# A change to a kernel

A Trainium2 kernel in raw Bass. Each change is traced through the code before it is run; then its result is given, and at the end why.

## The inputs

From the reference program:

~~~python
D_MODEL = 1024
BATCH = 1
SEQ = 1024
DEPTH = 1
GRID_W = 64
CTX_LEN = 256
HEAD_DIM = 64
DIFF_HEADS = 4
DIFF_V_DIM = 2 * HEAD_DIM
GQA_HEADS = 8
GQA_KV_HEADS = 2
MIX_WIDTH = DIFF_HEADS * DIFF_V_DIM + GQA_HEADS * HEAD_DIM
IN_SIZES = (DIFF_HEADS * 2 * HEAD_DIM, DIFF_HEADS * 2 * HEAD_DIM, DIFF_HEADS * DIFF_V_DIM,
            GQA_HEADS * HEAD_DIM, GQA_KV_HEADS * HEAD_DIM, GQA_KV_HEADS * HEAD_DIM)
IN_WIDTH = sum(IN_SIZES)
ROPE_THETA = 10000.0
Q_BLOCK = 128
N_EXPERTS = 64
N_GROUPS = 8
TOPK_GROUPS = 4
TOP_K = 8
EXPERT_DIM = 256
SHARED_DIM = 256
ROUTED_SCALE = 2.5
EXPERT_BLOCK = 256
N_MOD = 6
EPS = 1e-6
kernel_name = "hybrid_diffattn_gqa_moe_dit_block"
_drawn_inputs = setup_inputs
def setup_inputs(seed: int = 0) -> dict:
    key = jax.random.key(seed)
    ks = jax.random.split(key, 32)
    f32 = jnp.float32
    def nrm(k, shape, scale):
        return jax.random.normal(k, shape, f32) * scale
    def gain(k, shape):
        return 1.0 + 0.1 * jax.random.normal(k, shape, f32)
    L, D = DEPTH, D_MODEL
    return {
        "x": nrm(ks[0], (BATCH, SEQ, D), 1.0),
        "c": nrm(ks[1], (BATCH, D), 1.0),
        "ctx": nrm(ks[2], (BATCH, CTX_LEN, D), 1.0),
        "c_ctx": nrm(ks[3], (D,), 1.0),
        "w_mod": nrm(ks[4], (L, D, N_MOD * D), D ** -0.5),
        "b_mod": nrm(ks[5], (L, N_MOD * D), 0.02),
        "g_pre_mix": gain(ks[6], (L, D)),
        "g_post_mix": gain(ks[7], (L, D)),
        "w_in": nrm(ks[8], (L, D, IN_WIDTH), D ** -0.5),
        "q_norm_g": gain(ks[9], (L, HEAD_DIM)),
        "k_norm_g": gain(ks[10], (L, HEAD_DIM)),
        "lambda_q1": nrm(ks[11], (L, HEAD_DIM), 0.1),
        "lambda_k1": nrm(ks[12], (L, HEAD_DIM), 0.1),
        "lambda_q2": nrm(ks[13], (L, HEAD_DIM), 0.1),
        "lambda_k2": nrm(ks[14], (L, HEAD_DIM), 0.1),
        "subln_g": gain(ks[15], (L, DIFF_V_DIM)),
        "w_out": nrm(ks[16], (L, MIX_WIDTH, D), MIX_WIDTH ** -0.5),
        "g_pre_ffn": gain(ks[17], (L, D)),
        "g_post_ffn": gain(ks[18], (L, D)),
        "w_router": nrm(ks[19], (L, D, N_EXPERTS), D ** -0.5),
        "router_bias": nrm(ks[20], (L, N_EXPERTS), 0.01),
        "w_exp_gate": nrm(ks[21], (L, N_EXPERTS, D, EXPERT_DIM), D ** -0.5),
        "w_exp_up": nrm(ks[22], (L, N_EXPERTS, D, EXPERT_DIM), D ** -0.5),
        "w_exp_down": nrm(ks[23], (L, N_EXPERTS, EXPERT_DIM, D), EXPERT_DIM ** -0.5),
        "w_sh_gate": nrm(ks[24], (L, D, SHARED_DIM), D ** -0.5),
        "w_sh_up": nrm(ks[25], (L, D, SHARED_DIM), D ** -0.5),
        "w_sh_down": nrm(ks[26], (L, SHARED_DIM, D), SHARED_DIM ** -0.5),
    }
def setup_inputs(seed=0):
    import zlib
    import numpy as np
    out = dict(_drawn_inputs(seed))
    spreads = {}
    factors = {}
    for name, (base, spread) in spreads.items():
        noise = np.random.default_rng([zlib.crc32(name.encode()), seed]).standard_normal(out[name].shape)
        drawn = base * np.exp(spread * noise) if base else spread * noise
        out[name] = __import__('jax').numpy.asarray(drawn.astype(out[name].dtype))
    for name, factor in factors.items():
        out[name] = (out[name] * factor).astype(out[name].dtype)
    return out
~~~

## The kernel

This version passes the check below. Parts that the changes do not touch are left out, as marked.

~~~python
import math
from contextlib import ExitStack
import numpy as np
import concourse.bass as bass
from concourse import mybir
F32 = mybir.dt.float32
BF16 = mybir.dt.bfloat16
I32 = mybir.dt.int32
U32 = mybir.dt.uint32
ALU = mybir.AluOpType
ACT = mybir.ActivationFunctionType
AX = mybir.AxisListType
P = 128
D = 1024
KD = D // P
SEQ, CTX = 1024, 256
# ... lines 17 to 19 left out
HD = 64
DH, GH, GKV = 4, 8, 2
NP = 8
NH = 2 * NP
# ... lines 24 to 27 left out
E, FE = 64, 256
NG, TOPG, TOPK = 8, 4, 8
# ... lines 30 to 35 left out
NBLK = SEQ * TOPK // P + E
WS = 4
NPC = 6
SCALE = HD ** -0.5
# ... lines 40 to 42 left out
    def sb(self, st, name, shape, dt=F32):
        return st.enter_context(self.nc.sbuf_tensor(name, shape, dt))
    def pb(self, st, name, shape, dt=F32):
        return st.enter_context(self.nc.psum_tensor(name, shape, dt))
    def sem(self, st, name):
        return st.enter_context(self.nc.semaphore(name))
def chain(eng, s, start=0):
    n = [0]
    def step(ins):
        n[0] += 1
        ins.then_inc(s, 1)
        eng.wait_ge(s, start + n[0])
    step.n = n
    return step
A1, B1, A1C, B1C, A2, B2, G1, G2 = range(8)
def modulation(b, a, ident, rows, nlam, mhalf, w_in, s_win):
    nc = b.nc
    SL, SW = 2, 512
    NS = 6 * D // SW
    with ExitStack() as ph:
# ... lines 63 to 93 left out
        def _(sp):
# ... lines 95 to 99 left out
            with sp.Fori(1, NS // SL) as i:
                for u in range(SL):
                    sp.wait_ge(s_prod, i * SL + (u - SL + 1))
                    sp.dma_start(ring[:, u], wm[:, :, ds(i * (SL * SW) + u * SW, SW)]).then_inc(s_slab[u], 16)
            sp.dma_start(w_in[:], a["w_in"][0].rearrange("(k p) n -> p k n", p=P)).then_inc(s_win, 16)
        @block.scalar
        def _(act):
            act.dma_start(ident[:], a["k_ident"]).then_inc(s_small, 16)
            act.dma_start(sel[:], a["k_select"]).then_inc(s_small, 16)
            act.dma_start(brow[:], a["b_mod"].broadcast_to([2, 6 * D])).then_inc(s_small, 16)
            for j, g in enumerate(("g_pre_mix", "g_post_mix", "g_pre_ffn", "g_post_ffn")):
                act.dma_start(grow[:, j], a[g].broadcast_to([2, D])).then_inc(s_small, 16)
# ... lines 112 to 114 left out
            act.activation(sg[:], cs[:], ACT.Exp, scale=-1.0).then_inc(s_exp, 1)
            act.wait_ge(s_lam, 1)
            act.activation(lamt[:, 2:4], lamt[:, 0:2], ACT.Exp).then_inc(s_exp, 1)
            for n in range(1, 16, 2):
                act.wait_ge(s_bc, n + 1)
                r, h = divmod(n, 2)
                act.activation(rows[:, r, h * 512:(h + 1) * 512], ps[:, n % 8], ACT.Copy).then_inc(s_out, 1)
        @block.vector
        def _(dve):
# ... lines 124 to 132 left out
            nc.vector.tensor_reduce(lamt[:, 0:2], lamj[:], AX.X, ALU.add).then_inc(s_lam, 1)
# ... lines 134 to 137 left out
            with dve.Fori(0, NS // SL) as i:
                for u in range(SL):
                    dve.wait_ge(s_prod, i * SL + u + 1)
                    at = i * (SL * SW) + u * SW
                    nc.vector.tensor_tensor(mflat[:, ds(at, SW)], ps[0:2, u], brow[:, ds(at, SW)], ALU.add).then_inc(s_row, 1)
# ... lines 143 to 173 left out
def projections(b, a, ident, rows, mhalf, w_in, s_win, kT, vv, qT_d):
    nc = b.nc
    TURNS = KT_N // 2
    with ExitStack() as ph:
# ... lines 178 to 217 left out
        def _(sp):
# ... lines 219 to 223 left out
            def turn(i, last):
                if not last:
                    for u in range(2):
                        sp.wait_ge(s_T, i * NGR + (HG[u] + 2))
                        sp.dma_start(xt[u][:], xa[ds(i * (2 * P) + (2 + u) * P, P), :]).then_inc(s_x[u], 16)
                for u in range(2):
                    if not last:
                        sp.wait_ge(s_rope, i * 2 + (u + 1))
                        sp.dma_start(rt[u][:], rope[ds(i * (2 * P) + (2 + u) * P, P)]).then_inc(s_rt[u], 16)
# ... lines 233 to 240 left out
        def _(act):
            def square(i, u):
# ... lines 243 to 245 left out
                act.activation(junk[:], xt[u][:], ACT.Square, scale=D ** -0.5, accum_out=ssq[:, u, 0:1]).then_inc(s_sq, 1)
            def out_h(i, u):
                for g in range(2):
                    act.wait_ge(s_T, i * NGR + (HG[u] + g + 1))
                    act.activation(hT[u][:, 4 * g:4 * g + 4], psT[:, (HG[u] + g) % 3].rearrange("p (k n) -> p k n", k=4),
                                   ACT.Copy).then_inc(s_Te, 1)
# ... lines 252 to 268 left out
            def out_qk(i, u):
                for g, (cols, kind, at) in enumerate(QKG):
# ... lines 271 to 280 left out
                    act.activation(dst, src, ACT.Copy).then_inc(s_Te, 1)
            def turn(i, last):
# ... lines 283 to 301 left out
        def _(pool):
            def rstd_h(i, u, own):
                pool.wait_ge(s_sq, i * 2 + (u + 1))
                nc.gpsimd.tensor_tensor(ssq[:, u, 1:2], ssq[:, u, 0:1], mhalf[:, 16:17], ALU.add).then_inc(s_pool, 1)
                pool.wait_ge(s_pool, own)
                nc.gpsimd.tensor_tensor(ssq[:, u, 1:2], ssq[:, u, 1:2], mhalf[:, 0:1], ALU.pow).then_inc(s_rh, 1)
            def rstd_heads(i, u, own):
                pool.wait_ge(s_hv, i * 2 + (u + 1))
                nc.gpsimd.tensor_tensor(hss[:, 16:26], hss[:, 0:10], mhalf[:, 16:26], ALU.add).then_inc(s_pool, 1)
                pool.wait_ge(s_pool, own)
                nc.gpsimd.tensor_tensor(hss[:, 16:26], hss[:, 16:26], mhalf[:, 0:10], ALU.pow).then_inc(s_rr, 1)
            def turn(i, last):
# ... lines 314 to 324 left out
        def _(dve):
            STEPS = 2 * (1 + 6 + 1)
            def make_h(step, u, i):
# ... lines 328 to 331 left out
                nc.vector.tensor_tensor(xt[u][:], xt[u][:], rows[:, rb], ALU.add).then_inc(s_h, 1)
            def rotary(step, u, i):
# ... lines 334 to 361 left out
                nc.vector.tensor_tensor(t1[:], t1[:], t2[:], ALU.add).then_inc(s_rope, 1)
            def turn(i, last, base):
# ... lines 364 to 379 left out
        def _(pe):
# ... lines 381 to 410 left out
            def turn(i):
# ... lines 412 to 420 left out
def attention(b, a, ident, nlam, mhalf, kT, vv, qT_d, o_d):
    nc = b.nc
    CW = [(0, 512), (512, 512), (1024, 256)]
    with ExitStack() as ph:
# ... lines 425 to 470 left out
        def _(pool):
            pool.sem_inc(s_obfree, 1)
            with pool.Fori(0, NT) as i:
# ... lines 474 to 478 left out
                pool.sem_inc(s_carry, 1)
                pool.dma_start(o_d[ds(i * P, P), :], ob[:]).then_inc(s_od, 16)
                pool.wait_ge(s_od, i * 16 + 16)
                pool.sem_inc(s_obfree, 1)
        @block.scalar
        def _(act):
            act.sem_inc(s_exp, 3)
            with act.Fori(0, NT) as i:
                def exps(k):
                    act.wait_ge(s_nb, i * NH + (k + 1))
                    for j, (o, w) in enumerate(CW):
                        act.activation(pr[:, k % 2, o:o + w], psS[:, j, 0:w], ACT.Exp, bias=nb[:, k % 4:k % 4 + 1],
                                       scale=SCALE, accum_out=sm[:, k % 4, j:j + 1]).then_inc(s_exp, 1)
                exps(0)
                for k in range(NH):
                    for j in (0, 2):
                        o, w = CW[j]
                        act.wait_ge(s_tp, i * C3 + (3 * k + j + 1))
                        act.activation(pT[:, k % 2, o // P:(o + w) // P], psP[:, j, 0:w].rearrange("p (t n) -> p t n", n=P),
                                       ACT.Copy).then_inc(s_pta, 1)
# ... lines 499 to 501 left out
        def _(dve):
            dve.sem_inc(s_of, 2)
            dve.wait_ge(s_g, 16)
            first = chain(dve, s_dve)
            first(nc.vector.tensor_scalar_mul(sg[:], sg[:], 1.0 - LAM_INIT))
            STEPS = NH * 3 + DH * (2 + 3) + GH * 2
            with dve.Fori(0, NT) as i:
# ... lines 509 to 518 left out
                def finish(k):
# ... lines 520 to 527 left out
                    elif p < DH:
                        step(nc.vector.tensor_tensor(rs[:, 2:3], r, nlam[:], ALU.mult))
                        dve.wait_ge(s_of, i * NH + (k + 2))
                        nc.vector.scalar_tensor_tensor(o2[:], psO[:, k % 2, 0:DIFF_V], rs[:, 2:3], o1[:], ALU.mult, ALU.add).then_inc(s_of, 1)
                        dve.wait_ge(s_of, i * NH + (k + 3))
                        nc.vector.tensor_tensor_reduce(out=oj[:], in0=o2[:], in1=o2[:], scale=1.0 / DIFF_V, scalar=EPS,
                                                       op0=ALU.mult, op1=ALU.add, accum_out=rs[:, 3:4]).then_inc(s_ov, 1)
# ... lines 535 to 537 left out
                    else:
                        j = p - DH
                        at = 512 + (j + 4 * h) * HD
                        nc.vector.tensor_scalar_mul(ob[:, at:at + HD], psO[:, k % 2, 0:HD], r).then_inc(s_of, 1)
# ... lines 542 to 588 left out
def output_and_router(b, a, ident, rows, mhalf, x1, entry, mask, o_d, h2_d, y_d):
    nc = b.nc
    TURNS = NT // 2
    with ExitStack() as ph:
# ... lines 593 to 604 left out
        yb = [b.sb(ph, f"y_shared{u}", [P, D]) for u in range(2)]
        aT = b.sb(ph, "act_T", [P, 2, P])
# ... lines 607 to 615 left out
        psY = b.pb(ph, "ps_y", [P, 4, 512])
        psR = b.pb(ph, "ps_r", [P, 512])
        psG = b.pb(ph, "ps_g", [P, 512])
        S = {n: b.sem(ph, "r_" + n) for n in (
            "weights", "T", "Te", "proj", "sqP", "rs1", "x1", "sqX", "rs2", "h2", "logit", "expR", "gu", "expG",
            "act", "down", "yout", "routed", "h2_stored", "y_stored", "dve", "pool", "hold", "carry")}
# ... lines 622 to 628 left out
        def _(sp):
# ... lines 630 to 632 left out
            with sp.Fori(0, TURNS - 1) as i:
                for u in range(2):
                    sp.wait_ge(S["T"], i * GR + (GO[u] + 2))
                    sp.dma_start(ot[u][:], o_d[ds(i * (2 * P) + (2 + u) * P, P), :]).then_inc(s_o[u], 16)
                    sp.wait_ge(S["x1"], i * 2 + (u + 1))
                    sp.dma_start(xr[u][:], a["tokens"][ds(i * (2 * P) + (CTX + (2 + u) * P), P), :]).then_inc(s_xr[u], 16)
        @block.gpsimd
        def _(pool):
            with pool.Fori(0, TURNS) as i:
                for u in range(2):
                    m = ms[:, u]
                    pool.wait_ge(S["sqP"], i * 4 + (2 * u + 2))
                    nc.gpsimd.tensor_tensor(m[:, 2:3], m[:, 0:1], m[:, 1:2], ALU.add).then_inc(S["pool"], 1)
                    pool.wait_ge(S["pool"], i * 6 + (3 * u + 1))
                    nc.gpsimd.tensor_tensor(m[:, 3:4], m[:, 2:3], mhalf[:, 16:17], ALU.add).then_inc(S["pool"], 1)
# ... lines 648 to 650 left out
                    nc.gpsimd.tensor_tensor(m[:, 6:7], m[:, 5:6], mhalf[:, 16:17], ALU.add).then_inc(S["pool"], 1)
# ... lines 652 to 654 left out
                    pool.sem_inc(S["carry"], 1)
                    pool.dma_start(h2_d[ds(i * (2 * P) + u * P, P), :], h2[u][:]).then_inc(S["h2_stored"], 16)
                for u in range(2):
                    pool.wait_ge(S["yout"], i * 2 + (u + 3))
                    pool.sem_inc(S["carry"], 1)
                    pool.dma_start(y_d[ds(i * (2 * P) + u * P, P), :], yb[u][:]).then_inc(S["y_stored"], 16)
                pool.wait_ge(S["h2_stored"], i * 32 + 32)
                pool.wait_ge(S["y_stored"], i * 32 + 32)
                pool.sem_inc(S["hold"], 1)
        @block.scalar
        def _(act):
# ... lines 666 to 670 left out
            act.dma_start(bias[:], a["router_bias"].broadcast_to([P, E])).then_inc(S["weights"], 16)
            act.sem_inc(S["Te"], 2)
            act.sem_inc(S["yout"], 2)
            act.sem_inc(S["expR"], 1)
            with act.Fori(0, TURNS) as i:
                def out_T(dst, n, w=4):
                    act.wait_ge(S["T"], i * GR + (n + 1))
                    act.activation(dst, psT[:, n % 2, 0:w * P].rearrange("p (k n) -> p k n", n=P), ACT.Copy).then_inc(S["Te"], 1)
                def squares(u):
# ... lines 680 to 685 left out
                    act.activation(junk[:], x1[:, ds(i * 2 + u, 1)].rearrange("p o n -> p (o n)"), ACT.Square,
                                   scale=D ** -0.5, accum_out=ms[:, u, 5:6]).then_inc(S["sqX"], 1)
                    act.wait_ge(S["sqX"], i * 2 + (u + 1))
                def exps(u):
                    act.wait_ge(S["logit"], i * 2 + (u + 1))
                    act.activation(sc[:, u], psR[:, 0:E], ACT.Exp, scale=-1.0).then_inc(S["expR"], 1)
                    act.wait_ge(S["gu"], i * 2 + (u + 1))
                    act.activation(ga[u][:], psG[:, 0:FE], ACT.Exp, scale=-1.0).then_inc(S["expG"], 1)
                def y_out(u):
                    for h in range(2):
                        act.wait_ge(S["down"], i * 4 + (2 * u + h + 1))
# ... lines 697 to 709 left out
                for u in range(2):
                    out_T(aT[:], GA[u], 2)
# ... lines 712 to 715 left out
        def _(dve):
            STEPS = 2 * (2 + 3 + 23)
            dve.sem_inc(S["hold"], 1)
            dve.sem_inc(S["act"], 1)
            dve.wait_ge(S["weights"], NW * 16)
            with dve.Fori(0, TURNS) as i:
                step = chain(dve, S["dve"], i * STEPS)
                def residual(u):
                    X = x1[:, ds(i * 2 + u, 1)].rearrange("p o n -> p (o n)")
                    dve.wait_ge(s_xr[u], i * 16 + 16)
                    dve.wait_ge(S["rs1"], i * 2 + (u + 1))
                    Y = psY[:, 2 * u:2 * u + 2].rearrange("p b n -> p (b n)")
                    step(nc.vector.scalar_tensor_tensor(tmp[:], Y, ms[:, u, 4:5], rows[:, G1], ALU.mult, ALU.mult))
                    nc.vector.tensor_tensor(X, tmp[:], xr[u][:], ALU.add).then_inc(S["x1"], 1)
# ... lines 730 to 734 left out
                    nc.vector.tensor_tensor(h2[u][:].rearrange("p (k q) -> p q k", k=KD), tmp[:].rearrange("p (q k) -> p q k", k=KD),
                                            rows[:, B2].rearrange("p (q k) -> p q k", k=KD), ALU.add).then_inc(S["h2"], 1)
# ... lines 737 to 742 left out
                def route(u):
                    def steph(ins):
                        step(ins)
                        dve.sem_inc(S["carry"], 1)
# ... lines 747 to 750 left out
                    steph(nc.vector.tensor_tensor(sel, s, bias[:], ALU.add))
# ... lines 752 to 754 left out
                    steph(nc.vector.tensor_tensor(r8[:, 0], g8[:, :, 0], g8[:, :, 1], ALU.add))
# ... lines 756 to 759 left out
                    step(nc.vector.tensor_scalar(r8[:, 4], r8[:, 3], -1.0, BIG, ALU.add, ALU.mult))
# ... lines 761 to 764 left out
                    steph(nc.vector.tensor_tensor(v3(m), v3(m), pen, ALU.add))
# ... lines 766 to 768 left out
                    M = mask[:, ds(i * 2 + u, 1)].rearrange("p o e -> p (o e)")
                    nc.vector.tensor_copy(M, rw[:, 3])
                    step(nc.vector.tensor_tensor_reduce(out=W, in0=s, in1=rw[:, 3], scale=1.0, scalar=0.0, op0=ALU.mult,
                                                        op1=ALU.add, accum_out=r8[:, 1, 0:1]))
                    step(nc.vector.reciprocal(r8[:, 1, 1:2], r8[:, 1, 0:1]))
                    step(nc.vector.tensor_scalar(W, W, r8[:, 1, 1:2], ROUTED_SCALE, ALU.mult, ALU.mult))
                    EN = entry[:, ds(i * 2 + u, 1)].rearrange("p o e c -> p (o e) c")
# ... lines 776 to 787 left out
                assert step.n[0] == STEPS, step.n[0]
        @block.tensor
        def _(pe):
            pe.wait_ge(S["weights"], NW * 16)
            with pe.Fori(0, TURNS) as i:
                def free(n):
                    pe.wait_ge(S["Te"], i * GR + (n + 1))
                def t8(src, n0):
                    for g in range(2):
                        free(n0 + g)
                        for k in range(4):
                            c = (4 * g + k) * P
                            last = nc.tensor.transpose(psT[:, (n0 + g) % 2, k * P:(k + 1) * P], src[:, c:c + P], ident[:])
                        last.then_inc(S["T"], 1)
                for u in range(2):
# ... lines 803 to 806 left out
                    for h in range(2):
                        for k in range(KD):
                            last = nc.tensor.matmul(psY[:, 2 * u + h], oT[u][:, k], w_o[:, k, h * 512:(h + 1) * 512],
                                                    start=(k == 0), stop=(k == KD - 1))
                        last.then_inc(S["proj"], 1)
                for u in range(2):
# ... lines 813 to 816 left out
                    for k in range(KD):
                        last = nc.tensor.matmul(psR[:, 0:E], hT[u][:, k], w_r[:, k], start=(k == 0), stop=(k == KD - 1))
# ... lines 819 to 822 left out
                    last.then_inc(S["gu"], 1)
                for u in range(2):
                    pe.wait_ge(S["act"], i * 2 + (u + 2))
                    free(GA[u])
                    for k in range(2):
                        last = nc.tensor.transpose(psT[:, GA[u] % 2, k * P:(k + 1) * P], ga[u][:, k * P:(k + 1) * P], ident[:])
                    last.then_inc(S["T"], 1)
                    pe.wait_ge(S["Te"], i * GR + (GA[u] + 3))
                    for h in range(2):
                        for k in range(2):
                            last = nc.tensor.matmul(psY[:, 2 * u + h], aT[:, k], w_d[:, k, h * 512:(h + 1) * 512],
                                                    start=(k == 0), stop=(k == 1))
                        last.then_inc(S["down"], 1)
def routing_tables(b, a, ident, entry, mask, rank, tab):
    nc = b.nc
    with ExitStack() as ph:
        before = b.sb(ph, "before", [P, P])
# ... lines 840 to 842 left out
        w = b.sb(ph, "table_work", [P, 12, E])
        one = b.sb(ph, "ones_row", [P, E])
        ci = b.sb(ph, "count_int", [P, E], I32)
# ... lines 846 to 862 left out
        def _(pool):
# ... lines 864 to 867 left out
            nc.gpsimd.tensor_copy(entry[:, :, :, 1].rearrange("p t e -> p (t e)"), part[:].broadcast_to([P, NT * E]))
        @block.vector
        def _(dve):
# ... lines 871 to 878 left out
            step(nc.vector.scalar_tensor_tensor(rk, ps[:], 1.0, mf, ALU.add, ALU.mult))
            step(nc.vector.tensor_scalar_add(rk, rk, -1.0))
            cf, nbk, cum, ne, od, cmp, t0, t1, t2, t3 = (w[:, j] for j in range(10))
            step(nc.vector.tensor_scalar_add(cf, pc[:, 0:E], P - 1.0))
            step(nc.vector.tensor_copy(ci[:], cf))
            step(nc.vector.tensor_single_scalar(ci[:], ci[:], 7, ALU.arith_shift_right))
            step(nc.vector.tensor_copy(nbk, ci[:]))
            step(nc.vector.tensor_tensor_scan(cum, one[:], nbk, 0.0, ALU.mult, ALU.add))
            step(nc.vector.tensor_scalar_min(ne, nbk, 1.0))
            step(nc.vector.tensor_tensor_scan(od, one[:], ne, 0.0, ALU.mult, ALU.add))
            lastb, pcl, st, p3 = (col[:, j:j + 1] for j in range(4))
            step(nc.vector.tensor_scalar_add(lastb, cum[:, E - 1:E], -1.0))
            step(nc.vector.tensor_tensor(pcl, part[:], lastb, ALU.min))
            step(nc.vector.tensor_scalar(cmp, cum, pcl, None, ALU.is_le))
            step(nc.vector.tensor_tensor(t0, cmp, nbk, ALU.mult))
            step(nc.vector.tensor_tensor(t1, cmp, ne, ALU.mult))
            step(nc.vector.reduce_sum(cl[:, 0:1], cmp, AX.X))
            step(nc.vector.reduce_sum(st, t0, AX.X))
            step(nc.vector.reduce_sum(cl[:, 2:3], t1, AX.X))
            step(nc.vector.tensor_tensor(cl[:, 1:2], part[:], st, ALU.subtract))
            step(nc.vector.tensor_scalar_min(cl[:, 1:2], cl[:, 1:2], 8.0))
            step(nc.vector.tensor_scalar(t2, od, part[:], None, ALU.is_le))
            step(nc.vector.reduce_sum(cl[:, 3:4], t2, AX.X))
            step(nc.vector.tensor_scalar_add(p3, part[:], -(WS - 1.0)))
            step(nc.vector.tensor_scalar(t3, od, p3, None, ALU.is_le))
            step(nc.vector.tensor_tensor(t3, t3, nbk, ALU.mult))
            step(nc.vector.reduce_sum(cl[:, 4:5], t3, AX.X))
            step(nc.vector.tensor_scalar_min(cl[:, 3:4], cl[:, 3:4], E - 1.0))
            nc.vector.tensor_copy(cl[:, 5:6], lastb).then_inc(s_col, 1)
            dve.wait_ge(s_row, 1)
            for c in range(6):
                nc.vector.tensor_copy(tab[0:1, c, 0:P], pt[0:1, c // 3, (c % 3) * P:(c % 3 + 1) * P])
                step(nc.vector.tensor_copy(tab[0:1, c, P:P + 8],
                                           pt[0:1, c // 3, (c % 3 + 1) * P - 1:(c % 3 + 1) * P].broadcast_to([1, 8])))
# ... lines 913 to 918 stand in the diff
            for t in range(NT):
                nc.tensor.matmul(ps[:, t * E:(t + 1) * E], bb[:], mask[:, t], start=True, stop=(t == 0))
                for q in range(t):
                    nc.tensor.matmul(ps[:, t * E:(t + 1) * E], ones[:], mask[:, q], start=False, stop=(q == t - 1))
            for t in range(NT):
                last = nc.tensor.matmul(pc[:, 0:E], ones[:], mask[:, t], start=(t == 0), stop=(t == NT - 1))
            last.then_inc(s_rk, 2)
            pe.wait_ge(s_col, 1)
            for c in range(6):
                last = nc.tensor.matmul(pt[0:1, c // 3, (c % 3) * P:(c % 3 + 1) * P], cl[:, c:c + 1], ident[:],
                                        start=True, stop=True)
# ... lines 930 to 971 stand in the diff
            sp.dma_start(part[:, 0:1], a["k_part"]).then_inc(S["const"], 16)
            loaded = sp.value_load(tab[0:1, 5, 1:2], min_val=1, max_val=E)
            def load(n, u):
                e = read(sp, 3, n, E - 1)
                sp.dma_start(wgu[:, u, :, 0:FE], a["w_exp_gate"][0, ds(e, 1)].rearrange("o (p k) n -> (o p) k n", k=KD)).then_inc(s_w[u], 16)
                sp.dma_start(wgu[:, u, :, FE:], a["w_exp_up"][0, ds(e, 1)].rearrange("o (p k) n -> (o p) k n", k=KD)).then_inc(s_w[u], 16)
                sp.dma_start(wdn[:, u], a["w_exp_down"][0, ds(e, 1)].rearrange("o (k p) n -> p (o k) n", p=P)).then_inc(s_w[u], 16)
            load(0, 0)
            with sp.Fori(0, E // WS) as i:
                for u in range(WS):
                    n = i * WS + (u + 1)
                    with sp.If(n < loaded):
                        done = read(sp, 4, n, NBLK)
                        sp.wait_ge(S["dn"], done * 2 + 1)
                        load(n, (u + 1) % WS)
                        sp.wait_ge(s_w[u], i * 48 + 48)
                        sp.sem_inc(S["landed"], 1)
            for u in range(WS):
                with sp.If(((loaded + (WS - 1)) & (WS - 1)) == u):
                    sp.wait_ge(s_w[u], ((loaded + (WS - 1)) // WS) * 48)
# ... lines 992 to 1020 stand in the diff
                act.wait_ge(S["xT"], n * 2 + 1)
                act.activation(hT[:, 0:4], psX[:, 0].rearrange("p (k n) -> p k n", n=P), ACT.Copy).then_inc(S["hTa"], 1)
            def out_exp(n):
                act.wait_ge(S["gu"], n + 1)
                act.activation(ga[:], psG[:, 0:FE], ACT.Exp, scale=-1.0).then_inc(S["exp"], 1)
# ... lines 1026 to 1038 stand in the diff
            out_a(0)
# ... lines 1040 to 1047 stand in the diff
                e = read(dve, 0, n, E - 1)
                j = read(dve, 1, n, 8)
                if not head:
# ... lines 1051 to 1061 stand in the diff
                step(nc.vector.tensor_tensor(tk[:, 1:2], tk[:, 1:2], part[:, 1:2], ALU.mult))
                step(nc.vector.tensor_tensor(T, tk[:, 0:1], tk[:, 1:2], ALU.add))
# ... lines 1064 to 1071 stand in the diff
            def gate(n, step):
                dve.wait_ge(S["exp"], n + 1)
                step(nc.vector.tensor_scalar_add(gb[:], ga[:], 1.0))
# ... lines 1075 to 1101 stand in the diff
        def _(pe):
            def pieces(n, head=False):
                e = read(pe, 0, n, E - 1)
                pe.wait_ge(S["oh"], n + 1)
                if not head:
                    pe.wait_ge(S["piecesout"], n)
                for t in range(NT):
# ... lines 1109 to 1120 stand in the diff
                pe.wait_ge(S["landed"], q + 1)
                pe.wait_ge(S["hTa"], n + 1)
                pe.wait_ge(S["hTd"], n + 1)
                for k in range(KD):
# ... lines 1125 to 1155 stand in the diff
    nc = b.nc
    with ExitStack() as ph:
        yt = b.sb(ph, "y_tiles", [P, NT, D])
        junk = b.sb(ph, "f_square", [P, 2, D], BF16)
        ms = b.sb(ph, "f_mean", [P, 3, NT])
        s_y = [b.sem(ph, f"y_loaded{t}") for t in range(NT)]
        s_sq = b.sem(ph, "f_sq")
        s_rs = b.sem(ph, "f_rs")
        s_pool = b.sem(ph, "f_pool")
        s_o = b.sem(ph, "f_out")
        s_dve = b.sem(ph, "f_dve")
        s_st = b.sem(ph, "f_stored")
        block = ph.enter_context(nc.Block())
        @block.sync
        def _(sp):
            for t in range(NT):
                sp.dma_start(yt[:, t], y_d[t * P:(t + 1) * P, :]).then_inc(s_y[t], 16)
            for t in range(NT):
                sp.wait_ge(s_o, t + 1)
                sp.dma_start(out[0, t * P:(t + 1) * P, :], yt[:, t]).then_inc(s_st, 16)
            sp.wait_ge(s_st, NT * 16)
        @block.scalar
        def _(act):
            for t in range(NT):
                act.wait_ge(s_y[t], 16)
                if t >= 2:
                    act.wait_ge(s_sq, t - 1)
                act.activation(junk[:, t % 2], yt[:, t], ACT.Square, scale=D ** -0.5, accum_out=ms[:, 0, t:t + 1]).then_inc(s_sq, 1)
        @block.gpsimd
        def _(pool):
            for t in range(NT):
                pool.wait_ge(s_sq, t + 1)
                nc.gpsimd.tensor_tensor(ms[:, 1, t:t + 1], ms[:, 0, t:t + 1], mhalf[:, 16:17], ALU.add).then_inc(s_pool, 1)
# ... lines 1189 to 1191 left out
        def _(dve):
            step = chain(dve, s_dve)
            for t in range(NT):
                dve.wait_ge(s_rs, t + 1)
                step(nc.vector.scalar_tensor_tensor(yt[:, t], yt[:, t], ms[:, 2, t:t + 1], rows[:, G2], ALU.mult, ALU.mult))
                nc.vector.tensor_tensor(yt[:, t], yt[:, t], x1[:, t], ALU.add).then_inc(s_o, 1)
def ds(start, size):
    return bass.ds(start, size)
def program(nc, a, out):
    b = Build(nc)
    qT_d = nc.dram_tensor("qT_scratch", [KT_N, P, NP * P], F32).ap()
    o_d = nc.dram_tensor("o_scratch", [SEQ, D], F32).ap()
    h2_d = nc.dram_tensor("h2_scratch", [SEQ, D], F32).ap()
    y_d = nc.dram_tensor("y_scratch", [SEQ + P, D], F32).ap()
    with ExitStack() as top:
        ident = b.sb(top, "ident", [P, P])
        rows = b.sb(top, "mod_rows", [P, 8, D])
# ... lines 1209 to 1211 left out
        with ExitStack() as kv:
            with ExitStack() as ph:
                w_in = ph.enter_context(nc.sbuf_tensor("w_in_sb", [P, KD, INW], F32, side="right"))
                modulation(b, a, ident, rows, nlam, mhalf, w_in, s_win)
                kT = b.sb(kv, "kT", [P, 5, KEYS])
                vv = b.sb(kv, "values", [P, KT_N, VW])
                projections(b, a, ident, rows, mhalf, w_in, s_win, kT, vv, qT_d)
            attention(b, a, ident, nlam, mhalf, kT, vv, qT_d, o_d)
        x1 = b.sb(top, "x1", [P, NT, D])
        entry = b.sb(top, "entries", [P, NT, E, NPC], BF16)
        mask = b.sb(top, "chosen", [P, NT, E], BF16)
        output_and_router(b, a, ident, rows, mhalf, x1, entry, mask, o_d, h2_d, y_d)
        rank = b.sb(top, "rank", [P, NT, E])
        tab = b.sb(top, "block_table", [1, 6, P + 8], I32)
        routing_tables(b, a, ident, entry, mask, rank, tab)
        experts(b, a, ident, entry, rank, tab, h2_d, y_d)
        final(b, a, rows, mhalf, x1, y_d, out)
def rope_table():
    n = HD // 4
    inv = np.float32(10000.0) ** (-np.arange(n, dtype=np.float32) / np.float32(n))
    row = np.repeat(np.arange(SEQ // GRID_W), GRID_W).astype(np.float32)[:, None] * inv
    col = np.tile(np.arange(GRID_W), SEQ // GRID_W).astype(np.float32)[:, None] * inv
    t = np.zeros((KEYS, 2, HD), np.float32)
    t[:, 0] = 1.0
    t[CTX:, 0] = np.concatenate([np.cos(row)] * 2 + [np.cos(col)] * 2, axis=1)
    t[CTX:, 1] = np.concatenate([-np.sin(row), np.sin(row), -np.sin(col), np.sin(col)], axis=1)
    return t
def kernel(**inputs):
# ... lines 1240 to 1243 left out
    host["tokens"] = np.concatenate([np.asarray(inputs["ctx"])[0], np.asarray(inputs["x"])[0]], axis=0)
    select = np.zeros((2, 2, P), np.float32)
    select[0, 0] = select[1, 1] = 1.0
    tok = np.arange(P)
# ... lines 1248 to 1250 left out
    host["k_before"] = (tok[:, None] < tok[None, :]).astype(np.float32)
# ... lines 1252 to 1258 left out
    out = nc.dram_tensor("out", (1, SEQ, D), F32, kind="ExternalOutput").ap()
# ... lines 1260 to 1262 left out
~~~

## The check

Each version is built for the chip and then run in the instruction-level simulator with its race detector on. The run must end, and the outputs must be finite and agree with the reference within bounds. A version can fail by a data race, a semaphore race, a deadlock, NaN or inf, wrong values, a read of memory that it has not written, or a refusal by the build. The simulator fills memory that was never written with NaN and refuses most reads of bytes that still belong to an earlier tile.

## Change 1, to the kernel above

~~~diff
--- before.py
+++ after.py
@@ -913,6 +913,8 @@
             step(nc.vector.tensor_scalar_add(cl[0:1, 0:1], cum[0:1, E - 1:E], 0.0))
             step(nc.vector.tensor_copy(tab[0:1, 5, 0:1], cl[0:1, 0:1]))
             step(nc.vector.tensor_copy(tab[0:1, 5, 1:2], od[0:1, E - 1:E]))
+            step(nc.vector.tensor_scalar_add(tab[0:1, 5, 2:3], tab[0:1, 5, 0:1], 1))
+            nc.vector.tensor_single_scalar(tab[0:1, 5, 2:3], tab[0:1, 5, 2:3], 1, ALU.arith_shift_right)
         @block.tensor
         def _(pe):
             pe.wait_ge(s_cst, 1)
@@ -930,42 +932,46 @@
             last.then_inc(s_row, 1)
 def experts(b, a, ident, entry, rank, tab, h2_d, y_d):
     nc = b.nc
+    RING = 8
     with ExitStack() as ph:
         wgu = b.sb(ph, "w_gate_up", [P, WS, KD, 2 * FE])
         wdn = b.sb(ph, "w_down", [P, WS, 2, D])
         count = b.sb(ph, "count_row", [P, 9 * P])
         part = b.sb(ph, "partition_p", [P, 2])
         oh = b.sb(ph, "one_hot", [P, NT, P], BF16)
-        xg = b.sb(ph, "gathered", [P, D])
+        xg = [b.sb(ph, f"gathered{u}", [P, D]) for u in range(2)]
         hT = b.sb(ph, "gatheredT", [P, KD, P])
         ga = b.sb(ph, "e_gate_a", [P, FE])
         gb = b.sb(ph, "e_gate_b", [P, FE])
         aT = b.sb(ph, "e_act_T", [P, 2, P])
-        yb = b.sb(ph, "e_y", [P, D])
+        yb = [b.sb(ph, f"e_y{u}", [P, D]) for u in range(2)]
         pc = b.sb(ph, "e_pieces", [P, 8])
         tk = b.sb(ph, "e_token", [P, 4])
-        wr = b.sb(ph, "e_weight_ring", [P, 4])
-        sr = b.sb(ph, "e_target_ring", [P, 4])
-        wn = b.sb(ph, "e_weight", [P, 1])
-        ti = b.sb(ph, "e_gather_index", [P, 1], U32)
-        si = b.sb(ph, "e_target_index", [P, 1], U32)
+        wr = b.sb(ph, "e_weight_ring", [P, RING])
+        sr = b.sb(ph, "e_target_ring", [P, RING])
+        wn = b.sb(ph, "e_weight", [P, 2])
+        zero = b.sb(ph, "e_zero", [P, D])
+        ti = [b.sb(ph, f"e_gather_index{u}", [P, 1], U32) for u in range(2)]
+        si = [b.sb(ph, f"e_target_index{u}", [P, 1], U32) for u in range(2)]
         psX = b.pb(ph, "ps_x", [P, 2, 512])
         psG = b.pb(ph, "ps_gu", [P, 512])
         psA = b.pb(ph, "ps_a", [P, 512])
         psY = b.pb(ph, "ps_ye", [P, 2, 512])
         psI = b.pb(ph, "ps_i", [P, 512])
         S = {n: b.sem(ph, "e_" + n) for n in (
-            "const", "oh", "pieces", "piecesout", "tok", "gather", "xT", "hTa", "hTd", "gu", "exp", "act", "aTp",
-            "aT", "dn", "y0", "y1", "target", "scat", "scatok", "landed", "dve", "zero")}
+            "const", "oh", "pieces", "piecesout", "tok", "xT", "hTa", "hTd", "gu", "exp", "act", "aTp",
+            "aT", "dn", "y0", "y1", "target", "scat", "scatok", "landed", "dve", "carry", "zeroed")}
+        s_gather = [b.sem(ph, f"e_gathered{u}") for u in range(2)]
         s_w = [b.sem(ph, f"e_weights_loaded{u}") for u in range(WS)]
         block = ph.enter_context(nc.Block())
         def read(eng, c, at, hi):
             return eng.value_load(tab[0:1, c, ds(at, 1)], min_val=0, max_val=hi)
         def blocks(eng, body):
-            total = eng.value_load(tab[0:1, 5, 0:1], min_val=1, max_val=NBLK - 1)
-            with eng.Fori(0, total) as n:
-                body(n)
-            return total
+            turns = eng.value_load(tab[0:1, 5, 2:3], min_val=1, max_val=NBLK // 2)
+            with eng.Fori(0, turns) as i:
+                for u in range(2):
+                    body(i, i * 2 + u, u)
+            return turns
         @block.sync
         def _(sp):
             sp.dma_start(count[:], a["k_count"]).then_inc(S["const"], 16)
@@ -992,29 +998,33 @@
                     sp.sem_inc(S["landed"], 1)
         @block.gpsimd
         def _(pool):
-            def gather(n, first=False):
+            def gather(n, u, first=False):
                 pool.wait_ge(S["tok"], n + 1)
                 if not first:
-                    pool.wait_ge(S["xT"], n * 2)
-                pool.sem_inc(S["zero"], 1)
-                pool.indirect_dma_start(xg[:], None, h2_d, bass.IndirectOffsetOnAxis(ap=ti[:, 0:1], axis=0),
-                                        bounds_check=SEQ - 1).then_inc(S["gather"], 16)
-            def body(n):
-                gather(n + 3)
-                pool.wait_ge(S["y0"], n + 1)
-                pool.wait_ge(S["y1"], n + 1)
-                pool.wait_ge(S["target"], n + 1)
-                pool.sem_inc(S["zero"], 1)
-                pool.indirect_dma_start(y_d, bass.IndirectOffsetOnAxis(ap=si[:, 0:1], axis=0), yb[:], None,
-                                        bounds_check=SEQ + P - 1, compute_op=ALU.add).then_inc(S["scat"], 16)
+                    pool.wait_ge(S["xT"], n * 2 - 2)
+                pool.sem_inc(S["carry"], 1)
+                pool.indirect_dma_start(xg[u][:], None, h2_d, bass.IndirectOffsetOnAxis(ap=ti[u][:, 0:1], axis=0),
+                                        bounds_check=SEQ - 1).then_inc(s_gather[u], 16)
+            def body(i, n, u):
+                gather(n + 3, 1 - u)
                 pool.wait_ge(S["scat"], n * 16 + 16)
                 pool.sem_inc(S["scatok"], 1)
+                pool.wait_ge(S["y0"], n + 2)
+                pool.wait_ge(S["y1"], n + 2)
+                pool.sem_inc(S["carry"], 1)
+                pool.indirect_dma_start(y_d, bass.IndirectOffsetOnAxis(ap=si[u][:, 0:1], axis=0), yb[u][:], None,
+                                        bounds_check=SEQ + P - 1, compute_op=ALU.add).then_inc(S["scat"], 16)
+            nc.gpsimd.memset(zero[:], 0.0).then_inc(S["zeroed"], 1)
+            pool.wait_ge(S["zeroed"], 1)
+            pool.dma_start(y_d[SEQ:SEQ + P, :], zero[:]).then_inc(S["scat"], 16)
             pool.sem_inc(S["scatok"], 1)
-            gather(0, True)
-            gather(1)
-            gather(2)
-            total = blocks(pool, body)
-            pool.wait_ge(S["gather"], total * 16 + 48)
+            gather(0, 0, True)
+            gather(1, 1, True)
+            gather(2, 0)
+            turns = blocks(pool, body)
+            pool.wait_ge(s_gather[0], turns * 16 + 32)
+            pool.wait_ge(s_gather[1], turns * 16 + 16)
+            pool.wait_ge(S["scat"], turns * 32 + 16)
         @block.scalar
         def _(act):
             def out_x(n):
@@ -1026,13 +1036,14 @@
             def out_a(n):
                 act.wait_ge(S["aTp"], n + 1)
                 act.activation(aT[:], psA[:, 0:2 * P].rearrange("p (k n) -> p k n", n=P), ACT.Copy).then_inc(S["aT"], 1)
-            def body(n):
+            def body(i, n, u):
                 out_exp(n + 1)
-                out_x(n + 2)
                 act.wait_ge(S["target"], n + 1)
                 act.wait_ge(S["dn"], n * 2 + 2)
-                act.activation(yb[:, 0:512], psY[:, 0], ACT.Copy, scale=wn[:, 0:1]).then_inc(S["y0"], 1)
+                act.activation(yb[u][:, 0:512], psY[:, 0], ACT.Copy, scale=wn[:, u:u + 1]).then_inc(S["y0"], 1)
+                out_x(n + 2)
                 out_a(n + 1)
+            act.sem_inc(S["y0"], 1)
             out_x(0)
             out_exp(0)
             out_x(1)
@@ -1040,8 +1051,9 @@
             blocks(act, body)
         @block.vector
         def _(dve):
-            HEAD, STEPS = 1 + 3 * 6 + 3, 3 + 6 + 1
+            HEAD, STEPS = 1 + 4 * 6 + 3, 3 + 6 + 1
             dve.wait_ge(S["const"], 32)
+            dve.sem_inc(S["y1"], 1)
             first = chain(dve, S["dve"])
             first(nc.vector.tensor_scalar_add(part[:, 1:2], part[:, 0:1], float(SEQ)))
             def one_hot(n, head=False):
@@ -1051,11 +1063,11 @@
                     dve.wait_ge(S["pieces"], n)
                 nc.vector.tensor_tensor(oh[:], count[:, ds(j * P, P)].unsqueeze(1).broadcast_to([P, NT, P]),
                                         rank[:, :, ds(e, 1)].broadcast_to([P, NT, P]), ALU.is_equal).then_inc(S["oh"], 1)
-            def indices(n, step, head=False):
+            def indices(n, turn, u, step, head=False):
                 dve.wait_ge(S["pieces"], n + 1)
                 nc.vector.tensor_copy(pc[:, 0:NPC], psI[:, 0:NPC]).then_inc(S["piecesout"], 1)
                 dve.wait_ge(S["piecesout"], n + 1)
-                at = n & 3
+                at = n & (RING - 1)
                 W, T = wr[:, ds(at, 1)], sr[:, ds(at, 1)]
                 step(nc.vector.scalar_tensor_tensor(tk[:, 0:1], pc[:, 0:1], float(P), pc[:, 1:2], ALU.mult, ALU.add))
                 step(nc.vector.tensor_scalar(tk[:, 1:2], pc[:, NPC - 1:NPC], -1.0, 1.0, ALU.mult, ALU.add))
@@ -1064,8 +1076,8 @@
                 step(nc.vector.tensor_tensor(tk[:, 2:3], pc[:, 2:3], pc[:, 3:4], ALU.add))
                 step(nc.vector.tensor_tensor(W, tk[:, 2:3], pc[:, 4:5], ALU.add))
                 if not head:
-                    dve.wait_ge(S["gather"], n * 16)
-                nc.vector.tensor_copy(ti[:], tk[:, 0:1]).then_inc(S["tok"], 1)
+                    dve.wait_ge(s_gather[u], turn * 16)
+                nc.vector.tensor_copy(ti[u][:], tk[:, 0:1]).then_inc(S["tok"], 1)
             def out_x(n):
                 dve.wait_ge(S["xT"], n * 2 + 2)
                 nc.vector.tensor_copy(hT[:, 4:8], psX[:, 1].rearrange("p (k n) -> p k n", n=P)).then_inc(S["hTd"], 1)
@@ -1075,27 +1087,30 @@
                 step(nc.vector.reciprocal(gb[:], gb[:]))
                 step(nc.vector.tensor_tensor(gb[:], gb[:], psG[:, 0:FE], ALU.mult))
                 nc.vector.tensor_tensor(ga[:], gb[:], psG[:, FE:2 * FE], ALU.mult).then_inc(S["act"], 1)
-            def body(n):
+            def body(i, n, u):
                 step = chain(dve, S["dve"], n * STEPS + HEAD)
-                one_hot(n + 3)
+                dve.wait_ge(S["scatok"], n + 1)
+                step(nc.vector.tensor_copy(wn[:, u:u + 1], wr[:, ds(n & (RING - 1), 1)]))
+                nc.vector.tensor_copy(si[u][:], sr[:, ds(n & (RING - 1), 1)]).then_inc(S["target"], 1)
                 gate(n + 1, step)
-                indices(n + 3, step)
+                dve.wait_ge(S["dn"], n * 2 + 3)
+                nc.vector.tensor_scalar_mul(yb[u][:, 512:1024], psY[:, 1], wn[:, u:u + 1]).then_inc(S["y1"], 1)
                 out_x(n + 2)
-                dve.wait_ge(S["scatok"], n + 1)
-                step(nc.vector.tensor_copy(wn[:], wr[:, ds(n & 3, 1)]))
-                nc.vector.tensor_copy(si[:], sr[:, ds(n & 3, 1)]).then_inc(S["target"], 1)
-                dve.wait_ge(S["dn"], n * 2 + 3)
-                nc.vector.tensor_scalar_mul(yb[:, 512:1024], psY[:, 1], wn[:, 0:1]).then_inc(S["y1"], 1)
+                indices(n + 4, i + 2, u, step)
+                one_hot(n + 5)
                 assert step.n[0] == STEPS
             one_hot(0, True)
-            indices(0, first, True)
+            indices(0, 0, 0, first, True)
             one_hot(1)
-            indices(1, first)
+            indices(1, 0, 1, first, True)
             out_x(0)
             one_hot(2)
-            indices(2, first)
+            indices(2, 1, 0, first)
+            one_hot(3)
             gate(0, first)
+            indices(3, 1, 1, first)
             out_x(1)
+            one_hot(4)
             assert first.n[0] == HEAD
             blocks(dve, body)
         @block.tensor
@@ -1109,12 +1124,12 @@
                     last = nc.tensor.matmul(psI[:, 0:NPC], oh[:, t], entry[:, t, ds(e, 1)].rearrange("p o c -> p (o c)"),
                                             start=(t == 0), stop=(t == NT - 1))
                 last.then_inc(S["pieces"], 1)
-            def t_x(n):
-                pe.wait_ge(S["gather"], n * 16 + 16)
+            def t_x(turn, u):
+                pe.wait_ge(s_gather[u], turn * 16 + 16)
                 for g in range(2):
                     for k in range(4):
                         c = (4 * g + k) * P
-                        last = nc.tensor.transpose(psX[:, g, k * P:(k + 1) * P], xg[:, c:c + P], ident[:])
+                        last = nc.tensor.transpose(psX[:, g, k * P:(k + 1) * P], xg[u][:, c:c + P], ident[:])
                     last.then_inc(S["xT"], 1)
             def gate_up(n):
                 q = read(pe, 2, n, E - 1)
@@ -1125,31 +1140,35 @@
                     last = nc.tensor.matmul(psG[:], hT[:, k], wgu[:, ds(q & (WS - 1), 1), k].rearrange("p o n -> p (o n)"),
                                             start=(k == 0), stop=(k == KD - 1))
                 last.then_inc(S["gu"], 1)
+            def down(n):
+                q = read(pe, 2, n, E - 1)
+                pe.wait_ge(S["aT"], n + 1)
+                pe.wait_ge(S["y0"], n + 1)
+                pe.wait_ge(S["y1"], n + 1)
+                for h in range(2):
+                    for k in range(2):
+                        last = nc.tensor.matmul(psY[:, h], aT[:, k], wdn[:, ds(q & (WS - 1), 1), k, h * 512:(h + 1) * 512].rearrange("p o n -> p (o n)"),
+                                                start=(k == 0), stop=(k == 1))
+                    last.then_inc(S["dn"], 1)
             def t_a(n):
                 pe.wait_ge(S["act"], n + 1)
                 for k in range(2):
                     last = nc.tensor.transpose(psA[:, k * P:(k + 1) * P], ga[:, k * P:(k + 1) * P], ident[:])
                 last.then_inc(S["aTp"], 1)
-            def body(n):
-                pieces(n + 3)
+            def body(i, n, u):
                 gate_up(n + 1)
-                t_x(n + 2)
-                q = read(pe, 2, n, E - 1)
-                pe.wait_ge(S["aT"], n + 1)
-                pe.wait_ge(S["scatok"], n + 1)
-                for h in range(2):
-                    for k in range(2):
-                        last = nc.tensor.matmul(psY[:, h], aT[:, k], wdn[:, ds(q & (WS - 1), 1), k, h * 512:(h + 1) * 512].rearrange("p o n -> p (o n)"),
-                                                start=(k == 0), stop=(k == 1))
-                    last.then_inc(S["dn"], 1)
+                down(n)
+                t_x(i + 1, u)
+                pieces(n + 4)
                 t_a(n + 1)
             pe.sem_inc(S["dn"], 1)
             pieces(0, True)
             pieces(1)
-            t_x(0)
+            t_x(0, 0)
             pieces(2)
             gate_up(0)
-            t_x(1)
+            pieces(3)
+            t_x(0, 1)
             t_a(0)
             blocks(pe, body)
 def final(b, a, rows, mhalf, x1, y_d, out):
~~~

### Trace

1. Hunks in diff order.
 - routing_tables, DVE: `tab[0:1, 5, 2:3]` gets total+1, then is shifted right by 1.
 - experts, buffers: `xg`, `yb`, `ti`, `si` doubled; `wn` two columns; `wr`, `sr` ring of 8; new `zero`; `s_gather[2]`, "carry", "zeroed" replace "gather", "zero".
 - `blocks`: `turns` trips, two bodies each.
 - Pool: gathers alternate buffers, a zero DMA goes to the spare rows, the scatter is waited one block late.
 - ACT: `out_x` after the y0 copy; y0 starts at 1.
 - DVE: body reordered; indices run at n+4, one_hot at n+5; HEAD changed; y1 starts at 1.
 - PE: `down` split out, waits y0 and y1; `pieces(n + 4)`; `t_x(turn, u)`.

2. Table cell. `step` waits for each earlier write, so the +1 reads a settled `tab[5,0]` and the shift reads a settled sum. The int32 shift has the same form as the printed `ci` shift by 7. Row 5 was filled by the c=5 copies earlier, so index 2 is overwritten last. Does anything order the unsignalled shift before `value_load` on other engines? It is the last DVE instruction of its Block. The unsignalled Pool copy into `entry` also closes its engine's part there, and PE reads `entry` in the next Block, so the Block's end already has to carry such a write. The exit code itself is not printed; this is a residual doubt.

3. Trip counts. NBLK = 64+64 = 128. Total is at most 127, so turns is at most 64 = `NBLK // 2`; total 1 gives turns 1. The largest n is 127, and the deepest table read is n+5 = 132, below 136. What of the additional block when total is odd? `pcl` is clamped to the last block but `part - st` is not, so j passes the last expert's ranks, the one-hot is zero, the pieces are 0, weight is 0 and target is SEQ+p. It gathers row 0 (finite) and adds 0 to distinct spare rows. q stays at the last loaded slot.

4. Space. Outside `experts`: ident 512, rows 32768, x1 32768, entry 6144, mask 1024, rank 2048, tab 3264: 78528 bytes, plus nlam and mhalf, whose lines are left out (mhalf is used to column 25, so about 0.1 KiB). In experts: wgu 65536, wdn 32768, count 4608, part 8, oh 2048, xg 8192, hT 4096, ga and gb 2048, aT 1024, yb 8192, pc 32, tk 16, wr and sr 64, wn 8, zero 4096, ti and si 16: 132752. The sum is 211280 plus about 150. The Trainium skill's SBUF page gives about 208 KiB usable, 212992. About 1.5 KiB remains, enough for small alignment padding. PSUM is 2+1+1+2+1 = 7 banks.

5. Chain counts. Head: 1, four `indices` of 6, one `gate` of 3 = 28 = HEAD. Body: wn 1, gate 3, indices 6 = 10 = STEPS. Both asserts hold.

6. Gathers. Gather m uses buffer m%2: head 0, 1, 2, then body n issues n+3 into 1-u, the right parity. It waits xT >= 2m-2, which is t_x(m-2) finished, so `xg` is free and the previous count on that semaphore has landed. m=1 with first=True would have waited 0. The skill's DMA page warns about two flights sharing one semaphore; here each slot has its own. t_x(n+2) waits (i+1)*16+16, gather n+2's full count. `indices(n + 4, i + 2, u)` waits (i+2)*16, so gather n+2 no longer reads `ti[u]`. Tail: gathers 0 to 2T+2 give T+2 on parity 0 and T+1 on parity 1, matching 16T+32 and 16T+16.

7. Scatter. The zero DMA brings scat to 16, after the memset is waited through "zeroed". Body 0 waits 16, scatters to 32; body 1 waits 32; body n waits 16n+16; the tail waits 32T+16. Thus accumulations never overlap each other or the zero write. scatok is 1 at the start and n+2 after pool body n's wait. DVE body n waits n+1, so scatter n-2 has finished before `si[u]`, `wn` column u and `yb[u]` are rewritten; ACT inherits this through target.
 Pool no longer waits target: may it read `si` early? It waits y0 >= n+2; y0 starts at 1, so this needs ACT's copy n, and ACT waited target >= n+1. Closed transitively.

8. psY. down(n) needs y0 and y1 >= n+1: block 0 on the seeds, then both copies of block n-1. ACT reads bank 0 at dn 2n+2 while PE writes bank 1; DVE reads bank 1 at 2n+3. No same-bank overlap.

9. Other buffers.
 - psX: t_x(n+2) follows gate_up(n+1), which waited hTa and hTd >= n+2; head t_x(1) follows gate_up(0).
 - hT: refilled only on xT of a transpose issued after the preceding gate_up; the skill's TensorE page says matmuls complete in program order.
 - psG and ga: gate_up(n+2) comes after t_a(n+1), which waited act.
 - psA and aT: down(n) waits aT n+1 before t_a(n+1); out_a(n+1) waits t_a(n+1), issued after down(n).
 - psI and oh: pieces(n+4) waits piecesout n+4; one_hot(n+5) waits pieces n+5.
 - Rings: slot n is read in body n and overwritten by indices(n+8) in body n+4.

10. Deadlock, head. DVE indices(2) waits gather 0, which needs only tok 1. PE gate_up(0) needs out_x(0), done earlier on DVE and ACT. pieces(3) needs oh 4, issued before gate(0), and piecesout 3 from indices(2). t_x(0,1) needs gather 1. t_a(0) needs gate(0). indices(3) needs pieces(3), and out_x(1) needs xT 4; neither depends on t_a. All clear.

11. Deadlock, body n=0. PE gate_up(1) has hTa and hTd at 2. ACT out_exp(1) then feeds DVE gate(1). down(0) has aT 1 from the head and the seeds. t_x(2) needs gather 2, which needed xT 2 and tok 3. pieces(4) has oh 5 and piecesout 4. DVE gets dn 3, then xT 6, then pieces 5, and gather 2 for `ti[0]`. Pool gather(3) needs xT 4 and tok 4, both head results; the scatter needs y0 and y1 at 2. scatok 2 arrives in pool body 1 after gather 4, which needs tok 5 from DVE body 0 and xT 6. No cycle; trip n shifts every number alike. The last body's indices and pieces merely go unused.

12. SP's `dn` target `done * 2 + 1` still means seed 1 plus two per finished block; the phantom block only adds beyond the last target. The weight slots therefore remain protected.

13. The riskiest new access is Pool's scatter from `si[u]` and `yb[u]` without a target wait; `pool.wait_ge(S["y0"], n + 2)` closes it through ACT. The remaining doubts are the unsignalled last shift and the tight SBUF sum. No fault is found; the version is expected to pass.

Verdict before the run: it passes the check (chance of passing: 82 in 100).

### Result

The version passed the check.

## Why change 1 passed

A near version failed with a semaphore race:

~~~text
SemaphoreRace: PE (I-5179) waits for semaphore $189 e_gather >= 16, which can be met by Pool (I-4372) (incremented it to 16) and also by Pool (I-4377) (incremented it to 32): on hardware the wait may pass after either.
~~~

From that version to this one (the hunks that bear on the fault; 4 others are left out):

~~~diff
--- before.py
+++ after.py
@@ -960,6 +960,7 @@
         psI = b.pb(ph, "ps_i", [P, 512])
         S = {n: b.sem(ph, "e_" + n) for n in (
-            "const", "oh", "pieces", "piecesout", "tok", "gather", "xT", "hTa", "hTd", "gu", "exp", "act", "aTp",
+            "const", "oh", "pieces", "piecesout", "tok", "xT", "hTa", "hTd", "gu", "exp", "act", "aTp",
             "aT", "dn", "y0", "y1", "target", "scat", "scatok", "landed", "dve", "carry", "zeroed")}
+        s_gather = [b.sem(ph, f"e_gathered{u}") for u in range(2)]
         s_w = [b.sem(ph, f"e_weights_loaded{u}") for u in range(WS)]
         block = ph.enter_context(nc.Block())
@@ -1004,6 +1005,6 @@
                 pool.sem_inc(S["carry"], 1)
                 pool.indirect_dma_start(xg[u][:], None, h2_d, bass.IndirectOffsetOnAxis(ap=ti[u][:, 0:1], axis=0),
-                                        bounds_check=SEQ - 1).then_inc(S["gather"], 16)
-            def body(n, u):
+                                        bounds_check=SEQ - 1).then_inc(s_gather[u], 16)
+            def body(i, n, u):
                 gather(n + 3, 1 - u)
                 pool.wait_ge(S["scat"], n * 16 + 16)
@@ -1022,5 +1023,6 @@
             gather(2, 0)
             turns = blocks(pool, body)
-            pool.wait_ge(S["gather"], turns * 32 + 48)
+            pool.wait_ge(s_gather[0], turns * 16 + 32)
+            pool.wait_ge(s_gather[1], turns * 16 + 16)
             pool.wait_ge(S["scat"], turns * 32 + 16)
         @block.scalar
@@ -1075,5 +1077,5 @@
                 step(nc.vector.tensor_tensor(W, tk[:, 2:3], pc[:, 4:5], ALU.add))
                 if not head:
-                    dve.wait_ge(S["gather"], n * 16 - 16)
+                    dve.wait_ge(s_gather[u], turn * 16)
                 nc.vector.tensor_copy(ti[u][:], tk[:, 0:1]).then_inc(S["tok"], 1)
             def out_x(n):
@@ -1095,17 +1097,17 @@
                 nc.vector.tensor_scalar_mul(yb[u][:, 512:1024], psY[:, 1], wn[:, u:u + 1]).then_inc(S["y1"], 1)
                 out_x(n + 2)
-                indices(n + 4, u, step)
+                indices(n + 4, i + 2, u, step)
                 one_hot(n + 5)
                 assert step.n[0] == STEPS
             one_hot(0, True)
-            indices(0, 0, first, True)
+            indices(0, 0, 0, first, True)
             one_hot(1)
-            indices(1, 1, first, True)
+            indices(1, 0, 1, first, True)
             out_x(0)
             one_hot(2)
-            indices(2, 0, first)
+            indices(2, 1, 0, first)
             one_hot(3)
             gate(0, first)
-            indices(3, 1, first)
+            indices(3, 1, 1, first)
             out_x(1)
             one_hot(4)
@@ -1123,6 +1125,6 @@
                                             start=(t == 0), stop=(t == NT - 1))
                 last.then_inc(S["pieces"], 1)
-            def t_x(n, u):
-                pe.wait_ge(S["gather"], n * 16 + 16)
+            def t_x(turn, u):
+                pe.wait_ge(s_gather[u], turn * 16 + 16)
                 for g in range(2):
                     for k in range(4):
@@ -1154,8 +1156,8 @@
                     last = nc.tensor.transpose(psA[:, k * P:(k + 1) * P], ga[:, k * P:(k + 1) * P], ident[:])
                 last.then_inc(S["aTp"], 1)
-            def body(n, u):
+            def body(i, n, u):
                 gate_up(n + 1)
                 down(n)
-                t_x(n + 2, u)
+                t_x(i + 1, u)
                 pieces(n + 4)
                 t_a(n + 1)
@@ -1167,5 +1169,5 @@
             gate_up(0)
             pieces(3)
-            t_x(1, 1)
+            t_x(0, 1)
             t_a(0)
             blocks(pe, body)
~~~

The easiest break was the completion count of the gathers. `gather(0, 0, True)` and `gather(1, 1, True)` skip the `xT` wait, so both can be in flight. In the near version both raised `e_gather`, and `t_x(0, 0)` waited for 16. The message says Pool I-4372 (to 16) and I-4377 (to 32) can each meet that wait; the counts 16 and 32 make these gathers 0 and 1.

The rule is the message's. The Trainium skill's DMA page agrees: engine increments from a later DMA can fill the count before the earlier data has landed, so each in-flight slot needs its own semaphore.

Here `.then_inc(s_gather[u], 16)` gives each parity its own. Within one parity, gather m waits `pool.wait_ge(S["xT"], n * 2 - 2)`, that is 2m-2, reached when t_x(m-2) finishes. That transpose had waited for gather m-2's full count, so one gather at most is outstanding per semaphore. `t_x(i + 1, u)` waits (i+1)*16+16, exactly gather n+2.

The kernel before the change could share one semaphore because gather m waited `xT` 2m, after t_x(m-1) had consumed gather m-1. The second buffer removed that protection. The pass settles nothing about the chip.

The trace in hindsight. The forecast was right. Step 6 decided it: own semaphore per slot, the 2m-2 wait, and tail counts 16T+32 and 16T+16, which recount correctly.

Step 11 is false in "scatok 2 arrives in pool body 1 after gather 4". `scatok` is seeded with 1 and pool body 0 raises it to 2, after gather 3 and the wait for scat 16; body 1 raises it to 3. Step 7's own n+2 says so. The lack of a cycle stands.

Step 13 names the scatter as riskiest, while the near version broke at the gather count.

The result settles, for the checker, the tight space in step 4 and the unsignalled last shift in step 2, which rested on unprinted Block exit code.

To carry over. When a second buffer lets two DMAs be in flight and a wait counts only one of them, check that each slot has its own completion semaphore and that the next DMA on that slot is issued only after the earlier one's full count was waited for.
